# A change to a kernel

A Trainium2 kernel in Tile. Each change is traced through the code before it is run; then its result is given, and at the end why.

## The inputs

From the reference program:

~~~python
D_MODEL = 1024
BATCH = 1
SEQ = 1024
DEPTH = 1
DEC_BATCH = 1
DEC_SEQ = 512
PAST_LEN = 128
D_RNN = D_MODEL
RG_BLOCKS = 16
RG_BW = D_RNN // RG_BLOCKS
RG_C = 8.0
CONV_W = 4
CONV_LEFT = 2
HEAD_DIM = 64
HEADS_PER_GROUP = 8
ATT_GROUPS = ((128, 1), (512, 4), (2048, 16))
N_GROUPS = len(ATT_GROUPS)
ATT_W = N_GROUPS * HEADS_PER_GROUP * HEAD_DIM
ATT_OUT = HEADS_PER_GROUP * HEAD_DIM
ATT_BLOCK = 64
ROT_DIM = HEAD_DIM // 4
ROPE_THETA = 500000.0
D_FF = ((-(-8 * D_MODEL // 3) + 255) // 256) * 256
N_MOD = 6
EPS = 1e-6
NEG_INF = -1e30
IN_SPLITS = (D_RNN, 2 * D_RNN, 2 * D_RNN + ATT_W, 2 * D_RNN + 2 * ATT_W, 2 * D_RNN + 3 * ATT_W)
IN_COLS = 2 * D_RNN + 3 * ATT_W + 2 * D_MODEL
kernel_name = 'griffin_dilated_window_adaln_encoder'
_drawn_inputs = setup_inputs
def setup_inputs(seed: int = 0) -> dict:
    key = jax.random.key(seed)
    ks = jax.random.split(key, 24)
    def nrm(k, shape, s):
        return jax.random.normal(k, shape, jnp.float32) * s
    a0 = jax.random.uniform(ks[15], (DEPTH, 2, D_RNN), jnp.float32, minval=0.9, maxval=0.999)
    return {
        'x_prompt': nrm(ks[0], (BATCH, SEQ, D_MODEL), 1.0),
        'x_sample': nrm(ks[1], (DEC_BATCH, DEC_SEQ, D_MODEL), 1.0),
        'c_prompt': nrm(ks[2], (BATCH, D_MODEL), 1.0),
        'c_sample': nrm(ks[3], (DEC_BATCH, D_MODEL), 1.0),
        'w_ada': nrm(ks[4], (DEPTH, D_MODEL, N_MOD * D_MODEL), 0.5 * D_MODEL ** -0.5),
        'b_ada': nrm(ks[5], (DEPTH, N_MOD * D_MODEL), 0.01),
        'norm1_g': 1.0 + nrm(ks[6], (DEPTH, D_MODEL), 0.02),
        'w_in': nrm(ks[7], (DEPTH, D_MODEL, IN_COLS), D_MODEL ** -0.5),
        'conv_w': nrm(ks[8], (DEPTH, CONV_W, D_RNN), CONV_W ** -0.5),
        'conv_b': nrm(ks[9], (DEPTH, D_RNN), 0.01),
        'rg_wa': nrm(ks[10], (DEPTH, 2, RG_BLOCKS, RG_BW, RG_BW), RG_BW ** -0.5),
        'rg_ba': nrm(ks[11], (DEPTH, 2, RG_BLOCKS, RG_BW), 0.01),
        'rg_wx': nrm(ks[12], (DEPTH, 2, RG_BLOCKS, RG_BW, RG_BW), RG_BW ** -0.5),
        'rg_bx': nrm(ks[13], (DEPTH, 2, RG_BLOCKS, RG_BW), 0.01),
        'rg_lambda': jnp.log(a0) - jnp.log1p(-a0),
        'w_br_rnn': nrm(ks[16], (DEPTH, D_RNN, D_MODEL), D_RNN ** -0.5),
        'w_br_attn': nrm(ks[17], (DEPTH, ATT_OUT, D_MODEL), ATT_OUT ** -0.5),
        'w_out': nrm(ks[18], (DEPTH, D_MODEL, D_MODEL), D_MODEL ** -0.5),
        'norm2_g': 1.0 + nrm(ks[19], (DEPTH, D_MODEL), 0.02),
        'w_ffn_in': nrm(ks[20], (DEPTH, D_MODEL, 2 * D_FF), D_MODEL ** -0.5),
        'w_ffn_out': nrm(ks[21], (DEPTH, D_FF, D_MODEL), D_FF ** -0.5),
        'final_g': 1.0 + nrm(ks[22], (D_MODEL,), 0.02),
    }
def setup_inputs(seed=0):
    import zlib
    import numpy as np
    out = dict(_drawn_inputs(seed))
    spreads = {}
    factors = {'b_ada': 4.696,
     'norm1_g': 8.0,
     'conv_b': 8.0,
     'rg_ba': 41.61,
     'rg_bx': 37.085,
     'norm2_g': 8.0,
     'final_g': 8.057}
    for name, (base, spread) in spreads.items():
        noise = np.random.default_rng([zlib.crc32(name.encode()), seed]).standard_normal(out[name].shape)
        drawn = base * np.exp(spread * noise) if base else spread * noise
        out[name] = __import__('jax').numpy.asarray(drawn.astype(out[name].dtype))
    for name, factor in factors.items():
        out[name] = (out[name] * factor).astype(out[name].dtype)
    return out
~~~

## The kernel

This version passes the check below. Parts that the changes do not touch are left out, as marked.

~~~python
from collections import deque
from contextlib import ExitStack
import numpy as np
import concourse.bass as bass
import concourse.tile as tile
from concourse import mybir
from concourse._compat import with_exitstack
F32 = mybir.dt.float32
F32R = mybir.dt.float32r
BF16 = mybir.dt.bfloat16
AF = mybir.ActivationFunctionType
ALU = mybir.AluOpType
PSUM = bass.MemoryType.PSUM
P = 128
D = 1024
KD = 8
SEQS = ((0, 1024), (1024, 512))
T = 1536
NCH = 3
CH = 512
NT = 12
NFF = 22
HT = 384
EPS = 1e-6
DILS = (1, 4, 16)
BIG = 1e30
FILL, NR, NA = (2, 5), 3, 3
# ... lines 28 to 59 stand in the diff
    x, cT, c, w_ada1, w_ada2, b_ada1, vecs, final_g, w_in, w_bra, w_brb, w_out, w_fi, w_fo, gw,
    rope, mask, ident, y_prompt, y_sample, dbg=None, manual=True,
):
    nc = tc.nc
    v, s, g_, pe, sp = nc.vector, nc.scalar, nc.gpsimd, nc.tensor, nc.sync
    def dram(name, shape):
        if dbg is not None and name in dbg:
# ... lines 67 to 73 stand in the diff
    x1d = dram("x1d", [T, D])
    ffd = dram("ffd", [NFF, P, T])
    h2d = dram("h2d", [2, KD, P, HT])
    hsd = dram("hsd", [7, P, 4, HT])
    gtd = dram("gtd", [2, 2, D])
    if manual:
        ctx.enter_context(tc.manual_schedule())
    const = ctx.enter_context(tc.tile_pool(name="const", bufs=1))
    act1 = ctx.enter_context(tc.tile_pool(name="act1", bufs=6))
    wts = ctx.enter_context(tc.tile_pool(name="wts", bufs=2))
    tmp = ctx.enter_context(tc.tile_pool(name="tmp", bufs=2))
    psm = ctx.enter_context(tc.tile_pool(name="psm", bufs=4, space=PSUM))
    pss = ctx.enter_context(tc.tile_pool(name="pss", bufs=4, space=PSUM))
    def mmb():
        return psm.tile([P, CH], F32, tag="mm", name="mm")
    def sdb():
        return pss.tile([P, CH], F32, tag="sd", name="sd")
    idt = const.tile([P, P], F32, name="idt")
    vec = const.tile([P, 144], F32, name="vec")
    AB = const.tile([P, 4, 2, KD], F32, name="AB")
    mod = const.tile([P, 4, 2, KD], F32, name="mod")
    st = const.tile([P, 64], F32, name="st")
    side = deque()
    debt = [0.0]
    def drive(gen, rate=1.0):
        for _ in gen:
            debt[0] += rate
            while debt[0] >= 1.0:
                debt[0] -= 1.0
                if side:
                    side.popleft()()
    def drain():
        while side:
            side.popleft()()
    class Stream:
        def __init__(self, srcs, pool=wts, shape=(P, KD, P), raw="raw", hi="hi", lo="lo", rb=None):
            self.srcs, self.pool, self.shape = srcs, pool, list(shape)
# ... lines 111 to 119 left out
        def split(self, n, eng=v):
            self.load(n)
            while self.ns < min(n, len(self.srcs)):
                t = self.raws.pop(self.ns)
# ... lines 124 to 128 left out
        def get(self, i):
            self.load(i + 1)
            self.split(i + 1)
            return self.parts.pop(i)
# ... lines 133 to 136 left out
    def split(t, hi, lo, eng=v):
        s.copy(out=hi, in_=t)
        eng.tensor_tensor(out=lo, in0=t, in1=hi.bitcast(F32), op=ALU.subtract)
    def mm3(ps, w, xs, nk, k0=0, first=True, last=True):
        hi, lo = w
        xh, xl = xs
        for k in range(k0, nk):
            a = first and k == 0
            z = last and k == nk - 1
# ... lines 146 to 148 left out
    def rstd(dst, ss, n):
        a = st[:, 32:32 + n]
        b = st[:, 40:40 + n]
        v.tensor_scalar(out=a, in0=ss, scalar1=1.0 / D, scalar2=EPS, op0=ALU.mult, op1=ALU.add)
# ... lines 153 to 156 left out
        v.tensor_scalar(out=b, in0=b, scalar1=-0.5, scalar2=1.5, op0=ALU.mult, op1=ALU.add)
        v.tensor_tensor(out=dst, in0=dst, in1=b, op=ALU.mult)
    sp.dma_start(out=vec, in_=vecs)
    sp.dma_start(out=idt, in_=ident)
    h = []
    WORDER = (0, 3, 1, 4, 2, 5, 6, 7, 8, 9, 10, 11)
    mgs = list(range(52, 68))
    zorder = [mgs.pop(0), mgs.pop(0)]
    for j in range(KD):
        zorder += [j, 8 + j]
        if j in FILL:
            zorder.append(mgs.pop(0))
# ... lines 169 to 175 left out
    p0 = p0s.enter_context(tc.tile_pool(reuse_waits="tile", name="p0", bufs=1))
# ... lines 177 to 181 left out
    v.tensor_copy(out=sel, in_=idt[:2, :2].unsqueeze(2).to_broadcast([2, 2, P]))
# ... lines 183 to 193 left out
    def loadx(t):
        a = p0.tile([P, D], F32, tag="x", bufs=8, name="xt")
        sp.dma_start(out=a, in_=x[t * P:(t + 1) * P, :])
        xt.append(a)
    def norm_sq(t):
        jk = p0.tile([P, D], BF16, tag="jk", name="jk")
        s.activation(out=jk, in_=xt[t], func=AF.Square, accum_out=st[:, t:t + 1])
# ... lines 201 to 232 left out
    def ada_bias(hf, q):
        kr = slice(4 * hf, 4 * hf + 4)
        v.tensor_tensor(out=AB[:, 1, q, kr], in0=AB[:, 1, q, kr], in1=vec[:, 104 + 4 * hf:108 + 4 * hf], op=ALU.add)
    def ada_done(hf):
        kr = slice(4 * hf, 4 * hf + 4)
# ... lines 238 to 245 left out
    def h_tiles():
        h.append(tuple(act1.tile([P, KD, CH], F32R, tag="a", name=nm) for nm in ("hh", "hl")))
    def h_tr(cc, k):
        ps = sdb()
# ... lines 250 to 252 left out
    def h_ev(cc, k, ps):
        hh, hl = h[cc]
        q = 0 if cc < 2 else 1
        tt = p0.tile([P, CH], F32, tag="ht", bufs=3, name="ht")
# ... lines 257 to 298 left out
        hi, lo = w
        ps = mmb()
# ... lines 301 to 303 left out
        mm3(ps, W, X, half, last=False)
        yield None
        mm3(ps, W, X, nk, k0=half, first=False)
        yield ps
    zi = [0]
    def ztile(evac):
        i = zi[0]
        zi[0] += 1
        w = zs.get(i)
        for cc in range(NCH):
            for ps in zgroup(w, cc):
                if ps is not None:
                    evac(ps, cc)
                if cc == 0 and ps is None:
                    zs.ahead(i)
                yield
# ... lines 320 to 351 left out
        ps = [[next(gs[0][e]) for e in range(2)]]
# ... lines 353 to 355 left out
        ps.append([next(gs[1][e]) for e in range(2)])
# ... lines 357 to 388 left out
    with ExitStack() as sc:
        pr = sc.enter_context(tc.tile_pool(reuse_waits="tile", name="pr", bufs=1))
# ... lines 391 to 397 left out
        s.activation(out=tu, in_=tu, func=AF.Exp)
        v.tensor_scalar(out=tb, in0=tu, scalar1=2.0, scalar2=None, op0=ALU.add)
# ... lines 400 to 404 left out
        for n in (15, 13, 11, 9, 7, 5, 3, 1):
            v.tensor_tensor(out=acc, in0=acc, in1=tb, op=ALU.mult)
            v.tensor_scalar(out=acc, in0=acc, scalar1=1.0 / n, scalar2=None, op0=ALU.add)
        v.tensor_tensor(out=acc, in0=acc, in1=tu, op=ALU.mult)
        v.tensor_scalar(out=ta, in0=ta, scalar1=0.0, scalar2=8.0, op0=ALU.max, op1=ALU.mult)
        v.scalar_tensor_tensor(out=acc, in0=acc, scalar=16.0, in1=ta, op0=ALU.mult, op1=ALU.add)
        v.tensor_scalar(out=kk[:, 1], in0=kk[:, 0], scalar1=-1.0, scalar2=None, op0=ALU.mult)
        v.tensor_scalar(out=kk[:, 2], in0=kk[:, 0], scalar1=0.5, scalar2=None, op0=ALU.mult)
        def big(nm, dt=F32):
            return pr.tile([P, T], dt, tag="r", bufs=11, name=nm)
        def xr_evac(xp):
            def f(ps, cc):
                o = 2 + cc * CH if cc < 2 else 1028
                s.copy(out=xp[:, o:o + CH], in_=ps)
            return f
        def gr_evac(gg):
            def f(ps, cc):
                s.copy(out=gg[:, cc * CH:(cc + 1) * CH], in_=ps)
# ... lines 423 to 426 left out
        for i in range(1):
            gparts.append([pr.tile([P, 4, P], F32R, name=f"g{nm}{i}") for nm in ("hi", "lo")])
            for a in gparts[i]:
                v.tensor_copy(out=a, in_=zero)
        def gw_load(j):
# ... lines 432 to 434 left out
            for e in range(2):
                r = slice(64 * e, 64 * e + 64)
                split(a[r], hi[r, :, r], lo[r, :, r])
            return hi, lo
        def rnn_side(j, xp, gwp):
            R = {}
            def conv():
                xc = R["xc"] = big("xc")
                cw = [vec[:, 16 + 4 * j + n:17 + 4 * j + n] for n in range(4)]
                for b0, n, o in ((0, 1024, 0), (1026, 512, 1024)):
                    v.tensor_scalar(out=xc[:, o:o + n], in0=xp[:, b0:b0 + n], scalar1=cw[0],
                                    scalar2=vec[:, 48 + j:49 + j], op0=ALU.mult, op1=ALU.add)
                    for q in range(1, 4):
                        v.scalar_tensor_tensor(out=xc[:, o:o + n], in0=xp[:, b0 + q:b0 + q + n], scalar=cw[q],
                                               in1=xc[:, o:o + n], op0=ALU.mult, op1=ALU.add)
# ... lines 450 to 454 left out
            def gate(cc, dd):
                def f():
                    hi, lo = gwp
                    cols = slice(cc * CH, (cc + 1) * CH)
                    for a, nm in enumerate((f"r{dd}", f"i{dd}")):
                        q = 2 * dd + a
                        ps = sdb()
                        pe.matmul(ps, lhsT=hi[:, q], rhs=R["xh"][:, cols], start=True, stop=False)
                        pe.matmul(ps, lhsT=hi[:, q], rhs=R["xl"][:, cols], start=False, stop=False)
                        pe.matmul(ps, lhsT=lo[:, q], rhs=R["xh"][:, cols], start=False, stop=True)
                        s.activation(out=R[nm][:, cols], in_=ps, func=AF.Sigmoid,
                                     bias=vec[:, 56 + 8 * q + j:57 + 8 * q + j])
                return f
            def decay(dd):
                def f():
                    r, i = R[f"r{dd}"], R[f"i{dd}"]
                    a0 = R[f"a{dd}"] = big("a0")
                    s.activation(out=a0, in_=r, func=AF.Exp, scale=kk[:, 1, dd, j:j + 1])
                    s.activation(out=r, in_=r, func=AF.Tanh, scale=kk[:, 2, dd, j:j + 1])
                    g_.tensor_tensor(out=i, in0=i, in1=R["xc"], op=ALU.mult)
                    v.scalar_tensor_tensor(out=r, in0=a0, scalar=1.0, in1=r, op0=ALU.add, op1=ALU.mult)
                    v.tensor_scalar(out=a0, in0=r, scalar1=-1.0, scalar2=1.0, op0=ALU.mult, op1=ALU.add)
                    v.scalar_tensor_tensor(out=r, in0=a0, scalar=1.0, in1=r, op0=ALU.add, op1=ALU.mult)
# ... lines 478 to 481 left out
            def scan(dd):
                def f():
                    r, i, a0 = R[f"r{dd}"], R[f"i{dd}"], R[f"a{dd}"]
                    v.tensor_tensor(out=i, in0=i, in1=r, op=ALU.mult)
                    for b0, n in SEQS:
                        a_, u_, o_ = a0[:, b0:b0 + n], i[:, b0:b0 + n], r[:, b0:b0 + n]
                        if dd:
                            a_, u_, o_ = a_[:, ::-1], u_[:, ::-1], o_[:, ::-1]
                        v.tensor_tensor_scan(out=o_, data0=a_, data1=u_, initial=0.0, op0=ALU.mult, op1=ALU.add)
# ... lines 491 to 494 left out
            def fin():
                e0 = R["r0"]
                v.tensor_tensor(out=e0, in0=e0, in1=R["r1"], op=ALU.add)
                v.tensor_tensor(out=e0, in0=e0, in1=R["gg"], op=ALU.mult)
                g_.dma_start(out=rnnd[j], in_=e0)
# ... lines 500 to 506 left out
        for j in range(KD + 1):
            if prev:
                _, _, _, ga, d0, d1, rt, ge, s0, s1, fi = prev
                side.extend([nop, ga[0], ga[1], ga[2], ga[3], seq(ga[4], ga[5])])
            if j == KD:
                side.extend([nop, d0, d1, nop, seq(rt, ge), s0, s1, fi])
                break
            xp = pr.tile([P, T + 8], F32, tag="xp", name="xp")
            for o, n in ((0, 2), (1026, 2), (1540, 1)):
                g_.memset(xp[:, o:o + n], 0.0)
            drive(ztile(xr_evac(xp)))
            gwp = gw_load(j)
            cur = rnn_side(j, xp, gwp)
            gg = cur[0]["gg"] = big("gg")
            if prev:
                side.extend([cur[1], d0, d1, cur[2], seq(rt, ge), seq(s0, s1, fi)])
            else:
                side.extend([nop, cur[1], nop, cur[2]])
            drive(ztile(gr_evac(gg)))
            prev = cur
            if j in FILL:
                drive(mg_tile())
        for _ in range(NR):
            drive(mg_tile())
        drain()
# ... lines 532 to 538 stand in the diff
            if cc < 2:
                n = CH // d
                return dst[:, 0:1024].rearrange("p (r l) -> p l r", r=d)[:, cc * n:(cc + 1) * n, :]
            return dst[:, 1024:T].rearrange("p (r l) -> p l r", r=d)
        def seq_len(i):
            return SEQS[0][1] if i < 8 else SEQS[1][1]
        def unfold(dst, cc, d):
            b0, n = SEQS[0] if cc < 2 else SEQS[1]
            o, L = cc * CH - b0, n // d
            a = dst[:, b0:b0 + n].rearrange("p (l r) -> p r l", r=d)
            if L >= CH:
                return a[:, o // L:o // L + 1, o % L:o % L + CH]
            return a[:, o // L:(o + CH) // L, :]
        def unf(t, d):
            return t.rearrange("p (l r) -> p l r", r=d)
        def rope_evac(dst, d, scale):
            def f(ps, cc):
                t1 = pa.tile([P, CH], F32, tag="t1", name="t1")
                sh = pa.tile([P, CH], F32, tag="sh", name="sh")
                cols = slice(cc % 2 * CH, (cc % 2 + 1) * CH)
                v.scalar_tensor_tensor(out=t1, in0=ps, scalar=scale, in1=rp[:, 0, cols], op0=ALU.mult, op1=ALU.mult)
                v.stream_shuffle(sh, ps, SHUF)
                v.scalar_tensor_tensor(out=sh, in0=sh, scalar=scale, in1=rp[:, 1, cols], op0=ALU.mult, op1=ALU.mult)
                v.tensor_tensor(out=fold(dst, cc, d), in0=unf(t1, d), in1=unf(sh, d), op=ALU.add)
            return f
        def v_evac(dst, d):
            def f(ps, cc):
# ... lines 566 to 649 stand in the diff
                fs = []
                if 0 <= i - 2:
                    fs.append(stC(i - 2))
                if 0 <= i - 1 < NT:
                    fs.append(stB(i - 1))
                if i < NT:
                    fs.append(stA(i))
                slots.append(fs)
# ... lines 658 to 664 stand in the diff
                vf = pa.tile([P, T], F32, tag="vf", bufs=1, name="vf")
                drive(ztile(rope_evac(qf, DILS[g], -0.125)))
                drive(ztile(rope_evac(kf, DILS[g], 1.0)))
                drive(ztile(v_evac(vf, DILS[g])))
                att_side(g, j, qf, kf, vf, sg)
        for _ in range(NA):
            drive(mg_tile())
        drain()
    a2 = ctx.enter_context(ExitStack())
    act2 = a2.enter_context(tc.tile_pool(reuse_waits="tile", name="act2", bufs=4))
    def big2(nm, shape, dt=F32R):
        return act2.tile(shape, dt, tag="b", name=nm)
    att = []
    rnn = []
    def ada_slots(sl, first, last):
        def start():
            sp.dma_start(out=sl[:, 0:2, :], in_=c.partition_broadcast(P))
            s.activation(out=sl[:, 0:2, :], in_=sl[:, 0:2, :], func=AF.Silu)
            load(8 * first)
            load(8 * first + 1)
        def load(n):
            sp.dma_start(out=sl[:, 2 + n % 2, :], in_=w_ada2[8 + n])
        def ttr(n, q):
            def f():
                jk = tmp.tile([P, D], BF16, tag="t2", name="jk")
                v.tensor_tensor_reduce(out=jk, in0=sl[:, 2 + n % 2, :], in1=sl[:, q, :], scale=1.0, scalar=0.0,
                                       op0=ALU.mult, op1=ALU.add, accum_out=mod[:, n // 8, q, n % 8:n % 8 + 1])
                if q and n + 2 < 8 * last:
                    load(n + 2)
            return f
        def bias():
            bb = vec[:, 112:144].rearrange("p (a k) -> p a k", k=KD)
            for q in range(2):
                v.tensor_tensor(out=mod[:, first:last, q], in0=mod[:, first:last, q], in1=bb[:, first:last], op=ALU.add)
        return [start] + [ttr(n, q) for n in range(8 * first, 8 * last) for q in range(2)] + [bias]
    def gate_rows(i, m):
        ps = sdb()
        pe.transpose(ps[:16, :P], mod[:, m].rearrange("p a k -> p (a k)"), idt)
        gt = tmp.tile([16, P], F32, tag="t2", name="gt")
        s.copy(out=gt, in_=ps[:16, :P])
        g_.dma_start(out=gtd[i].rearrange("q (k p) -> (q k) p", p=P), in_=gt)
    def ada_second():
        def done():
            g2 = vec[:, 8:16].unsqueeze(1).to_broadcast([P, 2, KD])
            v.scalar_tensor_tensor(out=AB[:, 2], in0=mod[:, 2], scalar=1.0, in1=g2, op0=ALU.add, op1=ALU.mult)
            v.tensor_copy(out=AB[:, 3], in_=mod[:, 1])
        return ada_slots(big2("ada", [P, 4, D], F32), 0, 4) + [done, lambda: gate_rows(0, 0), lambda: gate_rows(1, 3)]
    with ExitStack() as sc:
        pc = sc.enter_context(tc.tile_pool(reuse_waits="tile", name="pc", bufs=2))
        def comb():
            S = {}
            ring = big2("ring", [P, 4096], F32)
            def load(i):
                cc, j = divmod(i, 4)
                S[i] = {}
                for n, g in enumerate((0, 1, 2)):
                    u = (3 * i + (n + 1) % 3) % 8
                    S[i][g] = ring[:, CH * u:CH * (u + 1)]
                    sp.dma_start(out=S[i][g], in_=od[g][j, :, cc * CH:(cc + 1) * CH])
            s3 = ring[:, 3072:3648].rearrange("p (g t m) -> p g t m", g=3, m=16)
            w3 = ring[:, 3648:3936].rearrange("p (g t m) -> p g t m", g=3, m=8)
            u3 = pc.tile([P, NT, 8], F32, name="u3", bufs=1)
            u4 = pc.tile([P, NT, 8], F32, name="u4", bufs=1)
            wp = pc.tile([P, NT, 56], F32, name="wp", bufs=1)
            wT = pc.tile([56, T], F32R, name="wT", bufs=1)
            pick = pc.tile([56, 24, 64], F32R, name="pick", bufs=1)
# ... lines 731 to 759 stand in the diff
                    pe.transpose(ps[:56, t * P:(t + 1) * P], wp[:, 4 * n + t, :], idt)
                cols = slice(n * CH, (n + 1) * CH)
                s.copy(out=wT[:, cols], in_=ps[:56])
                lo = wT[32:56, cols]
                v.tensor_tensor(out=lo, in0=ps[32:56], in1=lo.bitcast(F32), op=ALU.subtract)
            def work(i):
                cc, j = divmod(i, 4)
                o = S[i]
                ps = []
                for g in range(3):
                    ps.append(sdb())
                    pe.matmul(ps[g], lhsT=pick[:, 8 * g + 2 * j:8 * g + 2 * j + 2, :].rearrange("p h m -> p (h m)"),
                              rhs=wT[:, cc * CH:(cc + 1) * CH], start=True, stop=True)
                w = pc.tile([P, CH], F32, tag="w", bufs=1, name="w")
                s.copy(out=w, in_=ps[0])
                g_.tensor_tensor(out=o[0], in0=o[0], in1=w, op=ALU.mult)
                for g in (1, 2):
                    v.tensor_tensor(out=o[g], in0=o[g], in1=ps[g], op=ALU.mult)
                v.tensor_tensor(out=o[1], in0=o[1], in1=o[2], op=ALU.add)
                g_.tensor_tensor(out=o[0], in0=o[0], in1=o[1], op=ALU.add)
            def fin(i):
                cc, j = divmod(i, 4)
                if j == 0:
                    att.append(big2("att", [P, 2, 4, CH]))
                split(S.pop(i)[0], att[cc][:, 0, j], att[cc][:, 1, j])
# ... lines 785 to 792 stand in the diff
                    if i < NT:
                        work(i)
                    if i >= 1:
                        fin(i - 1)
                    if i + 2 < NT:
                        load(i + 2)
                side.append(f)
        comb()
        while mgi[0] < 14:
            drive(mg_tile(), 1.0)
        drain()
    with ExitStack() as sc:
        def rnn_load(cc):
            rh = act1.tile([P, KD, CH], F32R, tag="a", name="rh")
            rl = act1.tile([P, KD, CH], F32R, tag="a", name="rl")
            rnn.append((rh, rl))
# ... lines 809 to 813 left out
            for k in range(0, KD, 4):
                side.append(lambda k=k: f(k))
            for k in range(0, KD, 2):
                side.append(lambda k=k: g(k))
# ... lines 818 to 824 left out
        def gload(n):
            if n < KD * NCH:
                j, cc = glist[n]
                r = []
                for e in range(2):
                    t = pb.tile([P, CH], F32, tag=f"g{e}", bufs=2, name="gt")
                    g_.dma_start(out=t, in_=gated[8 * e + j, :, cc * CH:(cc + 1) * CH])
                    r.append(t)
                gq.append(r)
        i0 = zi[0]
        wl = [zs.get(i0), zs.get(i0 + 1)]
        def last2():
            for cc in range(NCH):
# ... lines 838 to 847 left out
                if cc == 1:
                    side.append(lambda: (was.load(2), wbs.load(1), gload(0), gload(1)))
                rnn_load(cc)
        drive(last2(), 1.5)
        def mgroup(wa, wb, j, cc):
# ... lines 853 to 857 left out
            for ps in zgroup(wb, cc, (att[cc][:, 0], att[cc][:, 1]), 4):
                if ps is not None:
                    v.tensor_tensor(out=ga, in0=ps, in1=ga, op=ALU.mult)
                    t = tmp.tile([P, CH], F32, tag="t2", name="mo")
                    g_.tensor_tensor(out=t, in0=gr, in1=ga, op=ALU.add)
                    g_.dma_start(out=mergd[j, :, cc * CH:(cc + 1) * CH], in_=t)
                yield
        raws = deque()
        def wload(k):
            a = wts.tile([P, D], F32, tag="raw", name="woraw")
            sp.dma_start(out=a, in_=w_out[k])
            raws.append(a)
        def wo_load():
            def f(k):
                if k % 4 == 0:
                    wo.append(tuple(act1.tile([P, 4, D], F32R, tag="a", name=nm) for nm in ("woh", "wol")))
# ... lines 874 to 879 left out
            for k in range(KD):
                side.append(lambda k=k: f(k))
        def merge():
            ww = {}
            for n, (j, cc) in enumerate(glist):
                if cc == 0:
                    ww[j] = was.get(j), wbs.get(j)
                if n == len(glist) - 3:
                    while side:
                        side.popleft()()
# ... lines 890 to 904 left out
        side.extend(ada_second())
        drive(merge(), 0.9)
# ... lines 907 to 917 left out
    PROD = (
        (1, ("u1", "g0", ALU.add), ("11", "22", ALU.add)),
        (2, ("u0", "u1", ALU.add), ("11", None, None)),
        (5, ("g0", "g1", ALU.add), ("22", None, None)),
        (6, ("u0", "g0", ALU.subtract), ("11", "12", ALU.add)),
        (7, ("g1", "u1", ALU.subtract), ("21", "22", ALU.add)),
        (4, ("u1", None, None), ("21", "11", ALU.subtract)),
        (3, ("g0", None, None), ("12", "22", ALU.subtract)),
# ... lines 926 to 935 left out
        hi, lo = (x[:, :, cols] for x in cparts(place[0][c]))
# ... lines 937 to 941 left out
        g_.tensor_tensor(out=t, in0=quads[a], in1=quads[b], op=op)
        s.copy(out=hi, in_=t)
# ... lines 944 to 948 left out
    def wo_tile(n, t):
# ... lines 950 to 968 left out
        for e in range(2):
            cols = slice(e * CH, (e + 1) * CH)
# ... lines 971 to 977 left out
        def scale():
            v.tensor_scalar(out=xin, in0=xin, scalar1=st[:, 48 + n % 2:49 + n % 2], scalar2=None, op0=ALU.mult)
        def half(b):
            def f():
# ... lines 982 to 984 left out
                for m in range(4):
                    k = 4 * b + m
                    s.activation(out=raw[n % 3][:, k], in_=ps[:, m * P:(m + 1) * P], func=AF.Identity,
                                 scale=AB[:, 2, q, k:k + 1], bias=AB[:, 3, q, k:k + 1])
# ... lines 989 to 1001 left out
    order = []
# ... lines 1003 to 1009 left out
    class Slots:
# ... lines 1011 to 1014 left out
        def at(self, i):
# ... lines 1016 to 1030 left out
        def get(self, i):
            self.load(i + 1)
            self.split(i + 1)
            return self.at(i)
# ... lines 1035 to 1048 left out
    nsum, nbuilt, sums, late = [0], [0], {}, []
# ... lines 1050 to 1089 left out
    with ExitStack() as sc:
# ... lines 1091 to 1094 left out
        halves = [(c, b) for c in range(7) if PROD[c][2][1] is not None for b in range(2)]
# ... lines 1096 to 1189 left out
    with ExitStack() as sc:
        po = sc.enter_context(tc.tile_pool(reuse_waits="tile", name="po", bufs=1))
        fgb = po.tile([P, D], F32, name="fgb")
# ... lines 1193 to 1195 left out
        for cc in range(NCH):
            q = 0 if cc < 2 else 1
            if q not in gt2:
                gt2[q] = po.tile([P, D], F32, tag="gt", name="gt2")
                sp.dma_start(out=gt2[q], in_=gtd[1, q:q + 1, :].partition_broadcast(P).rearrange("p a d -> p (a d)"))
            pp = [[(mmb if t < 2 else sdb)() for e in range(2)] for t in range(4)]
            xin = [po.tile([P, D], F32, tag="xin", bufs=8, name="xo") for t in range(4)]
            xs = [po.tile([P, D], F32, tag="xs", bufs=8, name="xs") for t in range(4)]
            for t in range(4):
                g_.dma_start(out=xin[t], in_=x1d[(4 * cc + t) * P:(4 * cc + t + 1) * P, :])
            last = cc == NCH - 1
            NK = NFF // 2 - (2 if last else 0)
            def prod(t, kp, parts, es=(0, 1)):
                fh, fl, wh, wl_ = parts
                cols = slice(t * P, (t + 1) * P)
                for k2 in range(2):
                    k = 2 * kp + k2
                    for (lt, w) in ((fh, wh), (fh, wl_), (fl, wh)):
                        for e in es:
                            pe.matmul(pp[t][e], lhsT=lt[:, k2, cols], rhs=w[:, k2, e * CH:(e + 1) * CH],
                                      start=(k == 0 and lt is fh and w is wh), stop=(k == NFF - 1 and lt is fl))
            for kp in range(NK):
                parts = ffs.get(n) + fos.get(n)
# ... lines 1219 to 1224 left out
                if side:
                    side.popleft()()
            def scale(t, pp=pp, xs=xs, q=q):
                for e in range(2):
                    cols = slice(e * CH, (e + 1) * CH)
                    v.tensor_tensor(out=xs[t][:, cols], in0=pp[t][e], in1=gt2[q][:, cols], op=ALU.mult)
            def dest(t):
                return y_prompt[0, t * P:(t + 1) * P, :] if t < 8 else y_sample[0, (t - 8) * P:(t - 7) * P, :]
            def post(t, cc=cc, xin=xin, xs=xs):
                a = xin[t]
                for e in range(2):
                    cols = slice(e * CH, (e + 1) * CH)
                    v.tensor_tensor(out=a[:, cols], in0=a[:, cols], in1=xs[t][:, cols], op=ALU.add)
                    s.activation(out=xs[t][:, cols], in_=a[:, cols], func=AF.Square,
                                 accum_out=st[:, 8 * e + t:8 * e + t + 1])
                v.tensor_tensor(out=st[:, 16 + t:17 + t], in0=st[:, t:t + 1], in1=st[:, 8 + t:9 + t], op=ALU.add)
                rstd(st[:, 20 + t:21 + t], st[:, 16 + t:17 + t], 1)
                for e in range(2):
                    cols = slice(e * CH, (e + 1) * CH)
                    v.scalar_tensor_tensor(out=a[:, cols], in0=a[:, cols], scalar=st[:, 20 + t:21 + t],
                                           in1=fgb[:, cols], op0=ALU.mult, op1=ALU.mult)
                    g_.dma_start(out=dest(4 * cc + t)[:, cols], in_=a[:, cols])
            def post_half(t, e):
                a, b = xin[t], xs[t]
                cols = slice(e * CH, (e + 1) * CH)
                v.tensor_tensor(out=b[:, cols], in0=pp[t][e], in1=gt2[q][:, cols], op=ALU.mult)
                v.tensor_tensor(out=a[:, cols], in0=a[:, cols], in1=b[:, cols], op=ALU.add)
                s.activation(out=pp[t][e], in_=a[:, cols], func=AF.Square,
                             accum_out=st[:, 8 * e + t:8 * e + t + 1])
                (v if e and t == 3 else g_).tensor_tensor(out=b[:, cols], in0=a[:, cols], in1=fgb[:, cols], op=ALU.mult)
            def post_last(t0, n):
                v.tensor_tensor(out=st[:, 16 + t0:16 + t0 + n], in0=st[:, t0:t0 + n], in1=st[:, 8 + t0:8 + t0 + n],
                                op=ALU.add)
                rstd(st[:, 20 + t0:20 + t0 + n], st[:, 16 + t0:16 + t0 + n], n)
                for t in range(t0 + n - 1, t0 - 1, -1):
# ... lines 1260 to 1262 left out
                    for e in range(2):
                        cols = slice(e * CH, (e + 1) * CH)
                        (s, sp)[e].dma_start(out=dest(4 * cc + t)[:, cols], in_=a[:, cols])
            if last:
                parts = [ffs.get(n + i) + fos.get(n + i) for i in range(2)]
# ... lines 1268 to 1276 left out
            else:
                for t in range(4):
                    scale(t)
                for t in range(4):
                    side.append(lambda t=t, f=post: f(t))
def tiled(w, m=P):
    k, n = w.shape
    return np.ascontiguousarray(w.reshape(k // P, P, n // m, m).transpose(2, 1, 0, 3)).reshape(n // m, P, (k // P) * m)
def cols(a):
    return np.ascontiguousarray(a.reshape(-1, KD, P).transpose(2, 0, 1)).reshape(P, -1)
def layouts(i):
    i = {k: np.asarray(a) for k, a in i.items()}
    w_ada, b_ada = i["w_ada"][0], i["b_ada"][0]
    o = {}
    o["x"] = np.concatenate([i["x_prompt"][0], i["x_sample"][0]], 0)
    o["c"] = np.concatenate([i["c_prompt"], i["c_sample"]], 0)
    o["cT"] = np.ascontiguousarray(o["c"].reshape(2, KD, P).transpose(2, 1, 0))
    sc1 = w_ada[:, D:2 * D].reshape(4, 2, P, 2, CH).transpose(3, 0, 2, 1, 4)
    o["w_ada1"] = np.ascontiguousarray(sc1).reshape(2, 4, P, D)
    rest = np.concatenate([w_ada[:, :D], w_ada[:, 2 * D:]], 1)
    o["w_ada2"] = np.ascontiguousarray(rest.T.reshape(40, P, D))
    o["b_ada1"] = np.ascontiguousarray(np.broadcast_to(b_ada[D:2 * D], (2, D)))
    rb = np.stack([i["rg_ba"][0], i["rg_bx"][0]], 1).reshape(4, D)
    conv_w = i["conv_w"][0].reshape(4, KD, P).transpose(2, 1, 0).reshape(P, 32)
    o["vecs"] = np.concatenate([
        cols(i["norm1_g"][0]), cols(i["norm2_g"][0]), conv_w, cols(i["conv_b"][0]),
        cols(rb), cols(i["rg_lambda"][0]), cols(b_ada[:D]), cols(b_ada[2 * D:].reshape(4, D))], 1)
# ... lines 1304 to 1308 left out
    fi = tiled(i["w_ffn_in"][0])
    o["w_fi"] = np.ascontiguousarray(np.stack([fi[:NFF], fi[NFF:]], 1)).reshape(2 * NFF, P, D)
    o["w_fo"] = i["w_ffn_out"][0].reshape(NFF, P, D)
    gw = np.stack([i["rg_wa"][0], i["rg_wx"][0]], 1).reshape(4, KD, 2, 64, 64)
    o["gw"] = np.ascontiguousarray(gw.transpose(1, 2, 3, 0, 4)).reshape(KD, P, 4, 64)
    o.update(constants())
    return o
def constants():
    inv = np.float32(500000.0) ** (-(np.arange(0, 16, 2, dtype=np.float32) / np.float32(16)))
    pos = np.arange(1024).astype(np.float32)
    ang = inv[:, None] * pos[None, :]
    rope = np.zeros((P, 2, 1024), np.float32)
    rope[:, 0] = 1.0
    for e in (0, 64):
# ... lines 1323 to 1334 stand in the diff
_OUTS = [((1, 1024, 1024), "float32"), ((1, 512, 1024), "float32")]
def kernel(**inputs):
    import concourse.bacc as bacc
    from concourse.bass_utils import run_bass_kernel_spmd
    nc = bacc.Bacc("TRN2", target_bir_lowering=False, num_devices=1)
    host = layouts(inputs)
    arrays, args = {}, []
    for name in _INS:
        a = np.ascontiguousarray(host[name])
        arrays[f"in_{name}_dram"] = a
        args.append(nc.dram_tensor(f"in_{name}_dram", a.shape, mybir.dt.from_np(a.dtype), kind="ExternalInput").ap())
    for i, (shape, dtype) in enumerate(_OUTS):
        dt = mybir.dt.from_np(np.dtype(dtype))
        args.append(nc.dram_tensor(f"out_{i}_dram", shape, dt, kind="ExternalOutput").ap())
# ... lines 1349 to 1352 left out
~~~

## The check

Each version is built for the chip and then run in the instruction-level simulator with its race detector on. The run must end, and the outputs must be finite and agree with the reference within bounds. A version can fail by a data race, a semaphore race, a deadlock, NaN or inf, wrong values, a read of memory that it has not written, or a refusal by the build. The simulator fills memory that was never written with NaN and refuses most reads of bytes that still belong to an earlier tile. Tile gives a tile its slot at its first write; tiles of one tag take their slots in the order in which the code first writes them, while other ready work may be reordered; a deadlock over slots is found when the kernel is built.

## Change 1, to the kernel above

~~~diff
--- before.py
+++ after.py
@@ -28,32 +28,17 @@
 SHUF = list(range(8, 16)) + list(range(8)) + list(range(16, 32))
 def att_plan(g):
     d = DILS[g]
-    blocks, tiles = [], []
-    if g == 2:
-        for i in range(NT):
-            blocks.append((P * i, P))
-            tiles.append((P * i, P, 256 if i < 8 else 384, [(i, 0, P)]))
-        return blocks, tiles
+    units = []
     for base, n in SEQS:
         L = n // d
-        for r in range(d):
-            b = base + r * L
-            if L == P:
-                blocks.append((b, P))
-                tiles.append((b, P, 64, [(len(blocks) - 1, 0, P)]))
-                continue
-            edges = [0] + list(range(64, L, P)) + [L]
-            first = len(blocks)
-            for a, e in zip(edges[:-1], edges[1:]):
-                blocks.append((b + a, e - a))
-            for i in range(L // P):
-                lo, hi = max(0, P * i - 64), min(L, P * i + 192)
-                use = []
-                for m in (first + i, first + i + 1):
-                    o, w = blocks[m]
-                    use.append((m, o - b - lo, w))
-                tiles.append((b + lo, hi - lo, 64 if i == 0 else 0, use))
-    return blocks, tiles
+        if L <= 64:
+            units += [(base + o, 64, 64 if L == 64 else 192) for o in range(0, n, 64)]
+            continue
+        for o in range(0, n, 64):
+            k = o % L
+            lo, hi = max(0, k - 64), min(L, k + 128)
+            units.append((base + o - k + lo, hi - lo, lo - k + 64))
+    return units
 @with_exitstack
 def encoder_kernel(
     ctx: ExitStack, tc: tile.TileContext,
@@ -67,7 +52,7 @@
             return dbg[name]
         return tc.dram_tile(shape, F32, name=name)
     od = [dram(f"od{g}", [4, P, T]) for g in range(3)]
-    statd = dram("statd", [3, T, 16])
+    statd = dram("statd", [3, T, 2, 8])
     rnnd = dram("rnnd", [KD, P, T])
     gated = dram("gated", [16, P, T])
     mergd = dram("mergd", [KD, P, T])
@@ -532,7 +517,7 @@
     with ExitStack() as sc:
         pa = sc.enter_context(tc.tile_pool(reuse_waits="tile", name="pa", bufs=2))
         rp = pa.tile([P, 2, 1024], F32, name="rp", bufs=1)
-        mk = pa.tile([P, 512], F32, name="mk", bufs=1)
+        mk = pa.tile([P, 256], F32, name="mk", bufs=1)
         sp.dma_start(out=rp, in_=rope)
         sp.dma_start(out=mk, in_=mask)
         def fold(dst, cc, d):
@@ -566,84 +551,92 @@
                 s.copy(out=fold(dst, cc, d), in_=unf(ps, d))
             return f
         def att_side(g, j, qf, kf, vf, sg):
-            blocks, tiles = att_plan(g)
-            order = [b for b in range(len(blocks)) if blocks[b][1] == P] + \
-                    [b for b in range(len(blocks)) if blocks[b][1] != P]
-            nfull = sum(1 for b in blocks if b[1] == P)
-            pos = {b: n for n, b in enumerate(order)}
-            vt = pa.tile([P, 16, P], F32, tag="vt", name="vt")
-            def vts(lo, hi):
+            units = att_plan(g)
+            small = DILS[g] == 16
+            vt = pa.tile([P, NT, P], F32, tag="vt", name="vt")
+            def vts(lo):
                 def f():
                     ps = sdb()
-                    n0 = order[lo]
-                    w = blocks[n0][1]
-                    for n in range(lo, hi):
-                        o, w = blocks[order[n]]
-                        pe.transpose(ps[:w, (n - lo) * P:(n - lo + 1) * P], vf[:, o:o + w], idt)
-                    s.copy(out=vt[:w, lo:hi, :], in_=ps[:w, :(hi - lo) * P].rearrange("p (n m) -> p n m", m=P))
+                    for n in range(4):
+                        pe.transpose(ps[:, n * P:(n + 1) * P], vf[:, (lo + n) * P:(lo + n + 1) * P], idt)
+                    s.copy(out=vt[:, lo:lo + 4, :], in_=ps.rearrange("p (n m) -> p n m", m=P))
                 return f
-            slots = []
-            for a, b in ((0, nfull), (nfull, len(order))):
-                for lo in range(a, b, 4):
-                    slots.append([vts(lo, min(lo + 4, b))])
+            slots = [[vts(lo)] for lo in range(0, NT, 4)]
             S = {}
+            hs = (slice(0, 64), slice(64, P))
+            def halves(i):
+                return (False, False) if small else (units[2 * i][1] == 192, units[2 * i + 1][1] == 192)
             def stA(i):
                 def f():
-                    ks, n, mc, use = tiles[i]
-                    ps = [sdb(), sdb()]
-                    sm = pa.tile([P, 2, 256], F32, tag="sm", bufs=2, name="sm")
-                    for e in range(2):
-                        r = slice(64 * e, 64 * e + 64)
-                        pe.matmul(ps[e][:, :n], lhsT=qf[r, P * i:P * i + P], rhs=kf[r, ks:ks + n],
-                                  start=True, stop=True)
-                    for e in range(2):
-                        v.tensor_tensor_reduce(out=sm[:, e, :n], in0=ps[e][:, :n], in1=mk[:, mc:mc + n],
-                                               scale=1.0, scalar=BIG, op0=ALU.add, op1=ALU.min,
-                                               accum_out=sg[:, i, 4 * j + e:4 * j + e + 1])
-                    for e in range(2):
-                        s.activation(out=sm[:, e, :n], in_=sm[:, e, :n], func=AF.Exp, scale=-1.0,
-                                     bias=sg[:, i, 4 * j + e:4 * j + e + 1], accum_out=sg[:, i, 4 * j + 2 + e:4 * j + 3 + e])
+                    ps = sdb()
+                    sm = pa.tile([P, 384], F32, tag="sm", bufs=2, name="sm")
+                    at, o = [], 0
+                    for u in ((2 * i, 2 * i + 1) if small else (2 * i + 1, 2 * i)):
+                        ks, n, mc = units[u]
+                        at.append((u, slice(o, o + n), slice(mc, mc + n)))
+                        for h in hs:
+                            pe.matmul(ps[h, o:o + n], lhsT=qf[h, 64 * u:64 * u + 64], rhs=kf[h, ks:ks + n],
+                                      start=True, stop=True)
+                        o += n
+                    for u, c, m in at:
+                        v.tensor_tensor_reduce(out=sm[:, c], in0=ps[:, c], in1=mk[:, m], scale=1.0, scalar=BIG,
+                                               op0=ALU.add, op1=ALU.min, accum_out=sg[:, u, 2 * j:2 * j + 1])
+                    for u, c, m in at:
+                        s.activation(out=sm[:, c], in_=sm[:, c], func=AF.Exp, scale=-1.0, bias=sg[:, u, 2 * j:2 * j + 1],
+                                     accum_out=sg[:, u, 2 * j + 1:2 * j + 2])
                     S[i] = sm
                 return f
             def stB(i):
                 def f():
-                    use = tiles[i][3]
                     sm = S[i]
-                    ps = sdb().rearrange("p (b e m) -> p b e m", b=2, e=2)
-                    pt = pa.tile([P, 2, 2, P], F32, tag="pt", name="pt")
-                    for b, (m, o, w) in enumerate(use):
-                        for e in range(2):
-                            pe.transpose(ps[:w, b, e, :], sm[:, e, o:o + w], idt)
-                    if len(use) == 2 and use[0][2] == use[1][2]:
-                        v.tensor_copy(out=pt, in_=ps)
+                    ps = sdb()
+                    before, after = halves(i)
+                    pt = pa.tile([P, 3, P], F32, tag="pt", name="pt")
+                    if small:
+                        cs = [0]
                     else:
-                        for b, (m, o, w) in enumerate(use):
-                            v.tensor_copy(out=pt[:w, b], in_=ps[:w, b])
-                    S[i] = pt
+                        no = units[2 * i + 1][1]
+                        cs = [no + (64 if before else 0), 0]
+                        if before or after:
+                            cs.insert(1, no - 64)
+                    for n, c in enumerate(cs):
+                        pe.transpose(ps[:, n * P:(n + 1) * P], sm[:, c:c + P], idt)
+                    n = len(cs)
+                    v.tensor_copy(out=pt[:, :n], in_=ps[:, :n * P].rearrange("p (n m) -> p n m", m=P))
+                    S[i] = pt, n
                 return f
             def stC(i):
                 def f():
-                    use = tiles[i][3]
-                    pt = S.pop(i)
+                    pt, n = S.pop(i)
+                    before, after = halves(i)
                     tt = i % 4
                     if tt == 0:
                         S["o"] = sdb()
-                    ps = S["o"]
-                    for b, (m, o, w) in enumerate(use):
-                        for e in range(2):
-                            h = slice(64 * e, 64 * e + 64)
-                            pe.matmul(ps[h, tt * P:(tt + 1) * P], lhsT=vt[:w, pos[m], h], rhs=pt[:w, b, e, :],
-                                      start=(b == 0), stop=(b == len(use) - 1))
+                    ps = S["o"][:, tt * P:(tt + 1) * P]
+                    mms = []
+                    if small:
+                        mms += [(hs[x], i, (lambda h, x=x: pt[hs[x], 0, h]), hs[x]) for x in range(2)]
+                    else:
+                        mms.append((slice(0, P), i, lambda h: pt[:, 0:n:n - 1, h], slice(0, P)))
+                        if before:
+                            mms.append((hs[1], i - 1, lambda h: pt[hs[1], 1, h], hs[0]))
+                        if after:
+                            mms.append((hs[0], i + 1, lambda h: pt[hs[0], 1, h], hs[1]))
+                    for x, (kr, b, w, cols) in enumerate(mms):
+                        for h in hs:
+                            pe.matmul(ps[h, cols], lhsT=vt[kr, b, h], rhs=w(h), start=small or x == 0,
+                                      stop=small or x == len(mms) - 1)
                     if tt == 3:
                         if i == 3:
                             S["of"] = pa.tile([P, T], F32, tag="of", bufs=1, name="of")
                         of = S["of"]
-                        s.copy(out=unfold(of, i // 4, DILS[g]), in_=ps.rearrange("p (r l) -> p r l", l=min(CH, seq_len(i) // DILS[g])))
+                        s.copy(out=unfold(of, i // 4, DILS[g]), in_=S["o"].rearrange("p (r l) -> p r l", l=min(CH, seq_len(i) // DILS[g])))
                         if i > 3:
                             lo, hi = (0, 1024) if i == 7 else (1024, T)
                             g_.dma_start(out=od[g][j, :, lo:hi], in_=of[:, lo:hi])
                         if i == NT - 1 and j == 3:
-                            g_.dma_start(out=statd[g].rearrange("(t p) m -> p t m", p=P), in_=sg)
+                            for e in range(2):
+                                g_.dma_start(out=statd[g, :, e].rearrange("(u q) m -> q u m", q=64), in_=sg[hs[e]])
                 return f
             nv = len(slots)
             for i in range(NT + 2):
@@ -658,7 +651,7 @@
             for fs in slots:
                 side.append(lambda fs=fs: [f() for f in fs])
         for g in range(3):
-            sg = pa.tile([P, NT, 16], F32, tag="sg", bufs=2, name="sg")
+            sg = pa.tile([P, 2 * NT, 8], F32, tag="sg", bufs=2, name="sg")
             for j in range(4):
                 qf = pa.tile([P, T], F32, tag="qk", bufs=4, name="qf")
                 kf = pa.tile([P, T], F32, tag="qk", bufs=4, name="kf")
@@ -731,29 +724,29 @@
             g_.memset(wp[:, :, 24:32], 0.0)
             for r, c0 in ((slice(0, 32), 0), (slice(32, 56), 32)):
                 n = r.stop - r.start
-                g_.tensor_copy(out=pick[r], in_=idt[r, c0:c0 + 24].unsqueeze(2).to_broadcast([n, 24, 64]))
+                v.tensor_copy(out=pick[r], in_=idt[r, c0:c0 + 24].unsqueeze(2).to_broadcast([n, 24, 64]))
             def weights():
                 for g in range(3):
                     for b0, n in SEQS:
-                        src = statd[g, b0:b0 + n].rearrange("(r t l) m -> l r t m", r=DILS[g], l=P // DILS[g])
+                        src = statd[g, b0:b0 + n].rearrange("t e m -> t (e m)").rearrange("(r t l) m -> l r t m", r=DILS[g], l=P // DILS[g])
                         sp.dma_start(out=s3[:, g, b0 // P:(b0 + n) // P, :], in_=src)
             def weights2():
-                sv = s3.rearrange("p g t (j a e) -> p g a (t j) e", a=2, e=2)
-                wv = w3.rearrange("p g t (j e) -> p g (t j) e", e=2)
-                uv, uw = (a.rearrange("p t (j e) -> p (t j) e", e=2) for a in (u3, u4))
-                v.tensor_tensor(out=uv, in0=sv[:, 0, 0], in1=sv[:, 1, 0], op=ALU.min)
-                v.tensor_tensor(out=uv, in0=uv, in1=sv[:, 2, 0], op=ALU.min)
+                sv = s3.rearrange("p g t (h a) -> p g a t h", a=2)
+                v.tensor_tensor(out=u3, in0=sv[:, 0, 0], in1=sv[:, 1, 0], op=ALU.min)
+                v.tensor_tensor(out=u3, in0=u3, in1=sv[:, 2, 0], op=ALU.min)
                 for g in range(3):
-                    v.tensor_tensor(out=wv[:, g], in0=uv, in1=sv[:, g, 0], op=ALU.subtract)
+                    v.tensor_tensor(out=w3[:, g], in0=u3, in1=sv[:, g, 0], op=ALU.subtract)
                 s.activation(out=w3, in_=w3, func=AF.Exp)
-                v.tensor_tensor(out=uv, in0=wv[:, 0], in1=sv[:, 0, 1], op=ALU.mult)
+                v.tensor_tensor(out=u3, in0=w3[:, 0], in1=sv[:, 0, 1], op=ALU.mult)
                 for g in (1, 2):
-                    v.tensor_tensor(out=uw, in0=wv[:, g], in1=sv[:, g, 1], op=ALU.mult)
-                    v.tensor_tensor(out=uv, in0=uv, in1=uw, op=ALU.add)
+                    v.tensor_tensor(out=u4, in0=w3[:, g], in1=sv[:, g, 1], op=ALU.mult)
+                    v.tensor_tensor(out=u3, in0=u3, in1=u4, op=ALU.add)
                 v.reciprocal(out=u3, in_=u3)
                 for o in (0, 32):
                     for g in range(3):
-                        v.tensor_tensor(out=wp[:, :, o + 8 * g:o + 8 * g + 8], in0=w3[:, g], in1=u3, op=ALU.mult)
+                        w = wp[:, :, o + 8 * g:o + 8 * g + 8].rearrange("p t (j e) -> p t e j", e=2)
+                        a, b = (x.rearrange("p t (e j) -> p t e j", e=2) for x in (w3[:, g], u3))
+                        v.tensor_tensor(out=w, in0=a, in1=b, op=ALU.mult)
             def weights3(n):
                 ps = sdb()
                 for t in range(4):
@@ -785,8 +778,9 @@
             weights()
             load(0)
             load(1)
-            side.extend([lambda: None] * 5)
+            side.extend([lambda: None] * 6)
             side.append(weights2)
+            side.extend([lambda: None] * 1)
             side.append(lambda: [weights3(n) for n in range(3)])
             for i in range(NT + 1):
                 def f(i=i):
@@ -1323,12 +1317,10 @@
         for a in (0, 8):
             rope[e + a:e + a + 8, 0] = np.cos(ang)
             rope[e + a:e + a + 8, 1] = np.sin(ang) * (-1.0 if a == 0 else 1.0)
-    mask = np.zeros((P, 512), np.float32)
-    p, q = np.arange(P)[:, None], np.arange(256)[None, :]
-    mask[:, :256] = np.where((q - p >= 0) & (q - p <= P), 0.0, BIG)
-    k = np.arange(P)[None, :]
-    mask[:, 256:384] = np.where(p // 64 == k // 64, 0.0, BIG)
-    mask[:, 384:] = np.where(p // 32 == k // 32, 0.0, BIG)
+    p, q = np.arange(P)[:, None] % 64, np.arange(192)[None, :]
+    mask = np.zeros((P, 256), np.float32)
+    mask[:, :192] = np.where((q - p >= 0) & (q - p <= P), 0.0, BIG)
+    mask[:, 192:] = np.where(p // 32 == q[:, :64] // 32, 0.0, BIG)
     return {"rope": rope, "mask": mask, "ident": np.eye(P, dtype=np.float32)}
 _INS = ["x", "cT", "c", "w_ada1", "w_ada2", "b_ada1", "vecs", "final_g", "w_in", "w_bra", "w_brb", "w_out", "w_fi",
         "w_fo", "gw", "rope", "mask", "ident"]
~~~

### Trace

1. The hunks in order.
- `att_plan`: returns 24 units `(ks, n, mc)` of 64 queries each.
- `statd`: `[3, T, 2, 8]`.
- `mk`: `[P, 256]`.
- `att_side`: `vt` is `[P, NT, P]`. `stA` uses one `sd` tile and `sm` `[P, 384]`. `stB` makes 1 to 3 transposes into `pt` `[P, 3, P]`. `stC` has new matmuls into `S["o"]`. `sg` leaves by two DMAs.
- `sg`: `[P, 24, 8]`.
- `comb`: `pick` copy moves to VectorE; `weights` and `weights2` take the new layout.
- Side queue: two more empty slots.
- `constants`: new mask.

2. Are the units right? For g=0, L=1024: u=0 is (0,128,64), u=1 is (0,192,0), u=2 is (64,192,0), u=15 is (896,128,0). For g=1, L=256: (0,128,64), (0,192,0), (64,192,0), (128,128,0). For g=1, second sequence, L=128: (b,128,64), (b,128,0). For g=2: n=64, with mc=64 for L=64 and mc=192 for L=32.
The mask admits `0 <= q - p <= 128` with p modulo 64. With q = key − lo + mc = key − k + 64, this is |key − query| ≤ 64. For L=64, q−p = key+64−p lies in 1..127, so all keys pass. For L=32, columns 192:256 compare 32-blocks. The largest mc+n is 256, the width of `mk`.

3. `stA`, indices. Non-small order is odd unit first, then even. i=0: u=1 takes columns 0:192, u=0 takes 192:320. Middle trip i=1: 0:192 and 192:384. i=7: u=15 takes 0:128, u=14 takes 128:320. All fit 512 and `sm`'s 384. Partitions are now (head, query), and both `h` are written before `ps[:, c]` is read. `sg[:, u, 2j]` is written by the reduce before it serves as bias; j=3 reaches column 7.

4. `stA`, PSUM bank. Do two row tiles share a bank? The old code had `ps = [sdb(), sdb()]`, one bank per `r`. The new code has one `ps = sdb()` and `pe.matmul(ps[h, o:o + n], lhsT=qf[h, ...], rhs=kf[h, ...])`. Row tile 0 writes partitions 0:64 and row tile 64 writes partitions 64:128 of that bank, back to back, four matmuls alternating. The Trainium skill's page "PSUM — Partial Sum Buffer" quotes the vendor that different row tiles cannot access one bank at the same time and that software must synchronise them. Its measured collision is for row tiles writing one bank × quadrant, and it gives bank × quadrant as the unit to guard. Here row tile 0 only touches quadrants 0-1 and row tile 64 only quadrants 2-3, so the measured condition is not met. Under the stricter vendor wording this would already be a conflict. The place stays doubtful, and step 7 tests the same question where quadrants coincide.

5. `stB`. i=0: before False, after True, no=192, cs=[192,128,0]. Column 192:320 is the even unit on keys 0..127. Column 0:128 is the odd unit on keys 0..127. Column 128:256 holds the odd unit's keys 128..191 (tile i+1, first half) in transposed rows 0:64. i=1: cs=[256,128,0]; the even unit covers keys 64..255, so 256:384 is keys 128..255, and rows 64:128 of the middle block are keys 64..127. i=7: no=128, cs=[192,64,0], reading up to 320, which was written. L=128: cs=[128,0]. Small: cs=[0], 128 columns written. Every read of `sm` lies in written columns, and `pt[:, :n]` copies only transposed columns.

6. `stC`, values. `pt[:, 0:n:n - 1, h]` selects blocks 0 and n−1 (even, odd), 128 moving columns against `vt[:, i, h]`. `before` adds `vt[hs[1], i - 1, h]` into columns 0:64; `after` adds `vt[hs[0], i + 1, h]` into columns 64:128. These match step 5. At i=11 `after` is False, and at i=8 `before` is False, so b stays in 0..11 and inside a sequence. `start` on x=0 clears bits in the quadrants of `h` only, and earlier tt columns are finished and keep their data. x=1,2 accumulate on set bits. In the small case every matmul has `start=True` on its own region. The lambdas read `pt` within the same call. The arithmetic holds.

7. `stC`, PSUM bank. Do different row tiles write one bank × quadrant? Run g=0, j=0, i=1, all into `S["o"]`, columns 128:256:
- x=0: K rows 0:128, outputs partitions 0:64, then 64:128.
- x=1: `kr = hs[1]`, rows 64:128, outputs `ps[0:64, 0:64]`, then `ps[64:128, 0:64]`.
- x=2: `kr = hs[0]`, rows 0:64, outputs `ps[0:64, 64:128]`, then `ps[64:128, 64:128]`.
The x=1 and x=2 matmuls have the same 64×64 tile size, different row tiles, and the same bank and quadrants. A different column range does not separate them: the same PSUM page says the hardware does not arbitrate and that such TensorE writes raise the collision error at four or more columns; these have 64. The Trainium skill's page "TensorE: Matmul & The Clock Gate" states that matmuls start and end in program order, but that those on distinct row groups run concurrently, a few nanoseconds apart. Program order therefore does not keep them apart. Tile gives two TensorE instructions queue order only, and no printed line puts a wait between x=1 and x=2. The matmul between the h=0 pair is itself on row tile 64. In the old `stC`, `vt[:w, ...]` and `pt[:w, ...]` always started at partition 0, so this conflict is new. The small case repeats it at every tile of g=2: `hs[0]` then `hs[1]` as `kr`, both into `ps[h, ...]`. This is an unordered PSUM bank conflict.

8. Statistics. `sg[hs[e]]` goes to `statd[g, :, e]` as token (u q), column m = 2j+a; 24×64 = 1536 = T. It is issued at i=11, j=3, after all `sg` columns are written. `(e m)` merges to 16 contiguous values, and index e·8+2j+a read as `(h a)` gives h = 4e+j. `wp` is written through `(j e) -> e j`, so column 2j+e holds head (j, e), which `pick[:, 8g+2j:8g+2j+2]` expects. Consistent.

9. Remaining places. The `pick` copy on VectorE has one SBUF input and starts at partitions 0 and 32; it writes F32R as `wT`'s subtract does on that engine, and all 56 rows are covered. Space shrinks: `vt` 8 to 6 KiB, `sm` 2 to 1.5 KiB, `pt` 2 to 1.5 KiB, `mk` halves, `sg` stays 768 bytes. `sd` demand falls from two tiles to one in `stA`, so with 4 slots no new cycle forms. The empty side slots only delay `weights2` and `weights3`, which still precede `work(0)`.

10. Weighing. Indices, masks, accumulation bits and layouts agree with the old computation, and no unwritten read, slot cycle or space fault was found. The fault is TensorE writes from different row tiles into one bank: possibly at the first `stA` (step 4), and with shared quadrants at `stC(1)` of g=0 (step 7), in the instruction stream on every schedule. Both are of one kind. The forecast is a failure by PSUM bank conflict.

Verdict before the run: it fails with a data race (chance of passing: 30 in 100).

### Result

The version failed with a data race.

~~~text
PsumBankConflict: PSUM bank conflict (core 0): PE WRITE(sd_3913) and the earlier PE WRITE(sd_3913) both use PSUM bank 4, partitions 0-31, and nothing orders them: the earlier instruction is PE instruction #2405 and engine PE is only synchronized with PE instructions through #2386. PSUM collision: two Tensor Engine matmuls from different row tiles (stationary operands at SBUF partitions 64 and 0, tiling mode 64x64) write the same PSUM bank quadrant (partitions 0-63 and 0-63) without ordering. The PE array runs different row tiles of one tiling mode concurrently; on trn2 this is NRT error 1004 (PSUM_COLLISION) at 4 or more fp32 columns per matmul and silently wrong sums at 1-2 columns.
Prior Instruction I-3955 :  PE Matmult out=[dt.float32@sd_3913_set+128:[[512, 64], [1, 64]]] in=[dt.float32@pt_3919_set+24704:[[384, 64], [1, 64]], dt.float32@vt_3766_set+98304:[[1536, 64], [1, 64]]] start_tensor_calc=False stop_tensor_calc=False tile_size=(64, 64) tile_position=(64, 0) 
Current Instruction I-3957 :  PE Matmult out=[dt.float32@sd_3913_set+192:[[512, 64], [1, 64]]] in=[dt.float32@pt_3919_set+128:[[384, 64], [1, 64]], dt.float32@vt_3766_set+256:[[1536, 64], [1, 64]]] start_tensor_calc=False stop_tensor_calc=True tile_size=(64, 64) tile_position=(0, 0) 
~~~

## Trying a fix

Step 7 found it: the message's I-3955 (rows 64, `start_tensor_calc=False`) is x=1 and I-3957 (rows 0) is x=2 of `stC`, both on partitions 0-63 of `sd_3913`. A repair must give every `stC` matmul all 128 rows, `small` included; zero columns in `sm` supply the empty halves.

~~~diff
--- before.py
+++ after.py
@@ -570,5 +570,5 @@
                 def f():
                     ps = sdb()
-                    sm = pa.tile([P, 384], F32, tag="sm", bufs=2, name="sm")
+                    sm = pa.tile([P, 448], F32, tag="sm", bufs=2, name="sm")
                     at, o = [], 0
                     for u in ((2 * i, 2 * i + 1) if small else (2 * i + 1, 2 * i)):
@@ -578,5 +578,7 @@
                             pe.matmul(ps[h, o:o + n], lhsT=qf[h, 64 * u:64 * u + 64], rhs=kf[h, ks:ks + n],
                                       start=True, stop=True)
-                        o += n
+                        o += n + 64
+                    z = at[0][1].stop
+                    g_.memset(sm[:, z:z + 64], 0.0)
                     for u, c, m in at:
                         v.tensor_tensor_reduce(out=sm[:, c], in0=ps[:, c], in1=mk[:, m], scale=1.0, scalar=BIG,
@@ -592,12 +594,15 @@
                     ps = sdb()
                     before, after = halves(i)
-                    pt = pa.tile([P, 3, P], F32, tag="pt", name="pt")
+                    pt = pa.tile([P, 4, P], F32, tag="pt", name="pt")
                     if small:
-                        cs = [0]
+                        cs = [0, 64]
                     else:
                         no = units[2 * i + 1][1]
-                        cs = [no + (64 if before else 0), 0]
-                        if before or after:
-                            cs.insert(1, no - 64)
+                        cs = [no + (128 if before else 64)]
+                        if before:
+                            cs.append(no)
+                        if after:
+                            cs.append(no - 64)
+                        cs.append(0)
                     for n, c in enumerate(cs):
                         pe.transpose(ps[:, n * P:(n + 1) * P], sm[:, c:c + P], idt)
@@ -615,16 +620,13 @@
                     ps = S["o"][:, tt * P:(tt + 1) * P]
                     mms = []
-                    if small:
-                        mms += [(hs[x], i, (lambda h, x=x: pt[hs[x], 0, h]), hs[x]) for x in range(2)]
-                    else:
-                        mms.append((slice(0, P), i, lambda h: pt[:, 0:n:n - 1, h], slice(0, P)))
-                        if before:
-                            mms.append((hs[1], i - 1, lambda h: pt[hs[1], 1, h], hs[0]))
-                        if after:
-                            mms.append((hs[0], i + 1, lambda h: pt[hs[0], 1, h], hs[1]))
-                    for x, (kr, b, w, cols) in enumerate(mms):
+                    mms.append((i, lambda h: pt[:, 0:n:n - 1, h], slice(0, P)))
+                    if before:
+                        mms.append((i - 1, lambda h: pt[:, 1, h], hs[0]))
+                    if after:
+                        mms.append((i + 1, lambda h: pt[:, n - 2, h], hs[1]))
+                    for x, (b, w, cols) in enumerate(mms):
                         for h in hs:
-                            pe.matmul(ps[h, cols], lhsT=vt[kr, b, h], rhs=w(h), start=small or x == 0,
-                                      stop=small or x == len(mms) - 1)
+                            pe.matmul(ps[h, cols], lhsT=vt[:, b, h], rhs=w(h), start=x == 0,
+                                      stop=x == len(mms) - 1)
                     if tt == 3:
                         if i == 3:
~~~

All `stC` matmuls now span 128 rows, so no two row tiles meet in a quadrant. Zeros meet only finite `vt` rows. Widest `sm` use is 192 + 64 + 192 = 448; four transposes fill 512 PSUM columns exactly. `pt` at 2 KiB and `sm` at 1.75 KiB stay within the kernel's earlier sizes. Remaining risks are `stA`'s shared bank with separate quadrants, and a fault in `comb` that the stop hid. Chance of passing: 83 in 100.

The patched version passed the check.

The run confirms that the collision is gone and that no fault in `comb` was hidden behind it; the patched version was not run on a chip. The patch cures the fault: every `stC` matmul takes all 128 rows. It gives up the half-height `stC` matmuls and adds a `g_.memset` per tile, plus one transpose where `small` holds or a tile has both neighbours. `stA` still puts two row tiles in one bank, on disjoint quadrants. The "must" before the patch was too strong: a PSUM tile for each row tile, with the parts combined afterwards, would also keep the row tiles apart (not tried).

## Why change 1 failed

The Trainium skill's page "PSUM — Partial Sum Buffer" decides it: matmuls from different row tiles of one tiling mode must not write one bank quadrant unordered, even at disjoint columns. The old `stC` read `vt[:w, ...]`, always from partition 0. By that page a chip would be harmed: 64 columns give error 1004 (not run on a chip). The vendor wording quoted there forbids `stA`'s shared bank too, so the pass does not settle that bank for the chip.

The trace in hindsight. Step 7 decided it by naming the x=1 and x=2 matmuls of `stC(1)`.

The doubt of step 4 is settled for the checker only: `stA` ran before the reported pair without a report, and the patched version keeps `ps[h, o:o + n]` in one bank. The second instance in step 7, the small case of g=2, was not reached in the failing run; the patched version removes it by contracting all rows against zeros. Step 9 rested the VectorE `pick` copy on an analogy with the `wT` subtract; the patched version keeps that line and passes. The value checks of steps 5 and 6 were not run on the unpatched lines; the patched version replaces the windows and the half-height entries, and its pass covers its own.

To carry over. When a change makes matmuls use different row tiles (operands that start at different ones of partitions 0, 32, 64 and 96), list for each PSUM bank the row tile and output quadrants of the matmuls that no wait separates. Two row tiles of one tiling mode that write the same bank quadrant unordered can collide even at disjoint columns, and program order does not separate them.
